# A change to a kernel

A Trainium2 kernel in Tile. Each change is traced through the code before it is run; then its result is given, and at the end why.

## The inputs

From the reference program:

~~~python
D_MODEL = 1024
BATCH = 1
SEQ = 512
DEPTH = 2
EPS = 1e-6
PLE_DIM = 256
D_FF = 2816
CONV_W = 4
HEAD_DIM = 64
LRU_WIDTH = D_MODEL // 4
LRU_BLOCKS = LRU_WIDTH // HEAD_DIM
LRU_BLOCK = LRU_WIDTH // LRU_BLOCKS
LRU_C = 8.0
ATT_WIDTH = D_MODEL // 2
ATT_HEADS = ATT_WIDTH // HEAD_DIM
ATT_KV_HEADS = 2
ATT_GROUP = ATT_HEADS // ATT_KV_HEADS
KV_WIDTH = ATT_KV_HEADS * HEAD_DIM
WINDOW = 128
BLOCK_Q = 128
REL_BUCKETS = 32
REL_MAX_DIST = 128
DN_WIDTH = D_MODEL // 4
DN_HEADS = DN_WIDTH // HEAD_DIM
DN_DK = HEAD_DIM
DN_DV = HEAD_DIM
DN_QK = DN_HEADS * DN_DK
DN_CHUNK = 64
D_MIX = LRU_WIDTH + ATT_WIDTH + DN_WIDTH
IN_SPLITS = (LRU_WIDTH, LRU_WIDTH,
             ATT_WIDTH, KV_WIDTH, KV_WIDTH,
             DN_QK, DN_QK, DN_WIDTH, DN_WIDTH,
             DN_HEADS, DN_HEADS)
D_IN = sum(IN_SPLITS)
kernel_name = "hymba_style_lru_swa_deltanet_macaron"
~~~

The reference program's inputs, by name, type and shape:

~~~text
x: float32 [1, 512, 1024]
p: float32 [2, 1, 512, 256]
ffn1_norm: float32 [2, 1024]
ffn1_w_gate: float32 [2, 1024, 2816]
ffn1_w_up: float32 [2, 1024, 2816]
ffn1_w_down: float32 [2, 2816, 1024]
mix_norm: float32 [2, 1024]
w_in: float32 [2, 1024, 2312]
lru_conv_w: float32 [2, 4, 256]
lru_conv_b: float32 [2, 256]
lru_w_a: float32 [2, 4, 64, 64]
lru_b_a: float32 [2, 256]
lru_w_x: float32 [2, 4, 64, 64]
lru_b_x: float32 [2, 256]
lru_lambda: float32 [2, 256]
attn_sinks: float32 [2, 8]
rel_bias: float32 [32, 8]
dn_conv_w: float32 [2, 4, 768]
dn_a_log: float32 [2, 4]
dn_dt_bias: float32 [2, 4]
dn_norm: float32 [2, 64]
w_out: float32 [2, 1024, 1024]
ffn2_norm: float32 [2, 1024]
ffn2_w_gate: float32 [2, 1024, 2816]
ffn2_w_up: float32 [2, 1024, 2816]
ffn2_w_down: float32 [2, 2816, 1024]
ple_norm: float32 [2, 1024]
ple_w_gate: float32 [2, 1024, 1024]
ple_w_proj: float32 [2, 256, 1024]
final_norm: float32 [1024]
~~~

## The kernel

This version passes the check below. Parts that the changes do not touch are left out, as marked.

~~~python
from contextlib import ExitStack
import numpy as np
import concourse.bass as bass
import concourse.tile as tile
from concourse import mybir
from concourse._compat import with_exitstack
F32 = mybir.dt.float32
F32R = mybir.dt.float32r
I32 = mybir.dt.int32
U32 = mybir.dt.uint32
AF = mybir.ActivationFunctionType
ALU = mybir.AluOpType
PSUM = bass.MemoryType.PSUM
L = 2
S = 512
D = 1024
KD = 8
F = 2816
NF = 22
NT = 4
EPS = 1e-6
NEG = -1.0e30
C_F1, C_MX, C_F2, C_PL = 0, 8, 16, 24
C_LCW, C_LCB, C_LBA, C_LBX, C_LAM = 32, 40, 42, 44, 46
C_DCW = 48
C_DTB, C_ALG, C_SNK, C_DNN = 72, 76, 80, 88
NPAR = 152
K_ID, K_ONE, K_TRI, K_BLK, K_MSK, K_HLF, K_LVL, K_D16, K_B16, K_M16 = 0, 128, 256, 384, 512, 640, 896, 1152, 1168, 1176
NCON = 1178
@with_exitstack
def trunk(ctx: ExitStack, tc: tile.TileContext, a, probe=None):
    nc = tc.nc
    V, A, G, T = nc.vector, nc.scalar, nc.gpsimd, nc.tensor
    def P(name, ap):
        if probe and name in probe:
            nc.sync.dma_start(out=probe[name], in_=ap)
    con = ctx.enter_context(tc.tile_pool(name="con", bufs=1))
    per = ctx.enter_context(tc.tile_pool(name="per", bufs=1))
    wrp = ctx.enter_context(tc.tile_pool(name="wrp", bufs=3))
    whp = ctx.enter_context(tc.tile_pool(name="whp", bufs=2))
    tmp = ctx.enter_context(tc.tile_pool(name="tmp", bufs=2))
    mm = ctx.enter_context(tc.tile_pool(name="mm", bufs=3, space=PSUM))
    sm = ctx.enter_context(tc.tile_pool(name="sm", bufs=3, space=PSUM))
    fl = ctx.enter_context(tc.tile_pool(name="fl", bufs=2, space=PSUM))
    cst = con.tile([128, NCON], F32, name="cst")
    par = con.tile([128, L, NPAR], F32, name="par")
    fin = con.tile([128, KD], F32, name="fin")
    hT = per.tile([128, KD, S], F32, name="hT")
    ident = cst[:, K_ID:K_ID + 128]
    ones = cst[:, K_ONE:K_ONE + 128]
    tri = cst[:, K_TRI:K_TRI + 128]
    blk = cst[:, K_BLK:K_BLK + 128]
# ... lines 53 to 58 left out
    def bc(ap, shape):
        return ap.to_broadcast(shape)
    def weight(src, k, n):
        raw = wrp.tile([128, k, n], F32, tag="wr", name="wr")
        nc.sync.dma_start(out=raw, in_=src)
        hi = whp.tile([128, k, n], F32R, tag="wh", name="wh")
        lo = whp.tile([128, k, n], F32R, tag="wl", name="wl")
        A.activation(out=hi, in_=raw, func=AF.Copy)
        V.tensor_tensor(out=lo, in0=raw, in1=hi.bitcast(F32), op=ALU.subtract)
        return hi, lo
    def split(x, hi, lo, psum=False):
        A.activation(out=hi, in_=x, func=AF.Copy)
        V.tensor_tensor(out=lo, in0=x, in1=hi.bitcast(F32), op=ALU.subtract)
    def mm3(out, wh, wl, xh, xl, start, stop):
        T.matmul(out=out, lhsT=wh, rhs=xh, start=start, stop=False)
        T.matmul(out=out, lhsT=wh, rhs=xl, start=False, stop=False)
        T.matmul(out=out, lhsT=wl, rhs=xh, start=False, stop=stop)
    def rsqrt(v, n, pool, tag):
        y = pool.tile([128, n], F32, tag=tag + "y", name=tag + "y")
        b = pool.tile([128, n], F32, tag=tag + "b", name=tag + "b")
        yi = pool.tile([128, n], I32, tag=tag + "i", name=tag + "i")
        V.tensor_scalar(out=yi, in0=v.bitcast(I32), scalar1=1, scalar2=None,
                        op0=ALU.logical_shift_right)
        V.tensor_scalar(out=y.bitcast(I32), in0=yi, scalar1=-1.0, scalar2=1597463007.0,
                        op0=ALU.mult, op1=ALU.add)
        for _ in range(4):
            V.scalar_tensor_tensor(out=b, in0=y, scalar=-0.5, in1=y, op0=ALU.mult, op1=ALU.mult)
            V.tensor_tensor(out=b, in0=b, in1=v, op=ALU.mult)
            V.scalar_tensor_tensor(out=y, in0=b, scalar=1.5, in1=y, op0=ALU.add, op1=ALU.mult)
        return y
    def log1p(z, n, pool, tag):
        s = pool.tile([128, n], F32, tag=tag + "s", name=tag + "s")
        q = pool.tile([128, n], F32, tag=tag + "q", name=tag + "q")
        r = pool.tile([128, n], F32, tag=tag + "r", name=tag + "r")
# ... lines 93 to 99 left out
        V.scalar_tensor_tensor(out=r, in0=r, scalar=2.0, in1=s, op0=ALU.add, op1=ALU.mult)
        return r
    def softplus(x, n, pool, tag):
        z = pool.tile([128, n], F32, tag=tag + "z", name=tag + "z")
        m = pool.tile([128, n], F32, tag=tag + "m", name=tag + "m")
        V.tensor_scalar(out=m, in0=x, scalar1=0.0, scalar2=None, op0=ALU.max)
        V.scalar_tensor_tensor(out=z, in0=m, scalar=-2.0, in1=x, op0=ALU.mult, op1=ALU.add)
        A.activation(out=z, in_=z, func=AF.Exp)
        r = log1p(z, n, pool, tag)
        V.tensor_tensor(out=r, in0=r, in1=m, op=ALU.add)
        return r
    def operand():
        return ([per.tile([128, S], F32R, tag=f"xh{k}", name=f"xh{k}") for k in range(KD)],
                [per.tile([128, S], F32R, tag=f"xl{k}", name=f"xl{k}") for k in range(KD)])
    class Norm:
        def __init__(self, gain):
            self.gain = gain
            self.acc = per.tile([128, S], F32, tag="acc", name="acc")
            self.xh, self.xl = operand() if gain is not None else (None, None)
        def add(self, k):
            h = hT[:, k, :]
            if self.gain is not None:
                xg = tmp.tile([128, S], F32, tag="xg", name="xg")
                V.tensor_scalar(out=xg, in0=h, scalar1=self.gain[:, k:k + 1], scalar2=None, op0=ALU.mult)
                split(xg, self.xh[k], self.xl[k])
            if k == 0:
                A.activation(out=self.acc, in_=h, func=AF.Square)
            else:
                sq = tmp.tile([128, S], F32, tag="sq", name="sq")
                A.activation(out=sq, in_=h, func=AF.Square)
                G.tensor_tensor(out=self.acc, in0=self.acc, in1=sq, op=ALU.add)
        def finish(self):
            ps = sm.tile([128, NT, 2], F32, tag="sm", name="ssc")
            for t in range(NT):
                T.matmul(out=ps[:, t, :], lhsT=self.acc[:, t * 128:(t + 1) * 128], rhs=ones[:, 0:2],
                         start=True, stop=True)
            v = per.tile([128, NT], F32, tag="nv", name="nv")
            V.tensor_scalar(out=v, in0=ps[:, :, 0], scalar1=1.0 / D, scalar2=EPS, op0=ALU.mult, op1=ALU.add)
            rc = rsqrt(v, NT, per, "n")
            dg = tmp.tile([128, S], F32, tag="sq", name="dg")
            for t in range(NT):
                V.tensor_scalar(out=dg[:, t * 128:(t + 1) * 128], in0=ident, scalar1=rc[:, t:t + 1],
                                scalar2=None, op0=ALU.mult)
            pr = sm.tile([128, S], F32, tag="sm", name="prow")
            T.matmul(out=pr, lhsT=ones, rhs=dg, start=True, stop=True)
            rb = per.tile([128, S], F32, tag="rb", name="rb")
            A.activation(out=rb, in_=pr, func=AF.Copy)
            return rc, rb
    def ffn(l, which, norm, gain):
        xh, xl = norm.xh, norm.xl
        with tc.tile_pool(name="ffn", bufs=1) as fp, tc.tile_pool(name="fft", bufs=2) as ft:
            ah = fp.tile([128, NF, S], F32R, name="ah")
            al = fp.tile([128, NF, S], F32R, name="al")
            rb = None
            for f in range(NF):
                gh, gl = weight(a[f"g{which}"][l, f], KD, 128)
                pg = mm.tile([128, S], F32, tag="mm", name="pg")
                for k in range(KD):
                    mm3(pg, gh[:, k, :], gl[:, k, :], xh[k], xl[k], k == 0, k == KD - 1)
                if rb is None:
                    _, rb = norm.finish()
                uh, ul = weight(a[f"u{which}"][l, f], KD, 128)
                pu = mm.tile([128, S], F32, tag="mm", name="pu")
                for k in range(KD):
                    mm3(pu, uh[:, k, :], ul[:, k, :], xh[k], xl[k], k == 0, k == KD - 1)
                gs = ft.tile([128, S], F32, tag="gs", name="gs")
                V.tensor_tensor(out=gs, in0=pg, in1=rb, op=ALU.mult)
                th = ft.tile([128, S], F32, tag="th", name="th")
                A.activation(out=th, in_=gs, func=AF.Tanh, scale=0.5)
                V.scalar_tensor_tensor(out=th, in0=th, scalar=1.0, in1=gs, op0=ALU.add, op1=ALU.mult)
                V.tensor_tensor(out=gs, in0=th, in1=pu, op=ALU.mult)
                split(gs, ah[:, f, :], al[:, f, :])
            nxt = Norm(gain)
            for d in range(KD):
                pd = mm.tile([128, S], F32, tag="mm", name="pd")
                for f0, n in ((0, 8), (8, 8), (16, 6)):
                    dh, dl = weight(a[f"d{which}"][l, d][:, f0:f0 + n, :], n, 128)
                    for f in range(n):
                        mm3(pd, dh[:, f, :], dl[:, f, :], ah[:, f0 + f, :], al[:, f0 + f, :],
                            f0 + f == 0, f0 + f == NF - 1)
                dt = ft.tile([128, S], F32, tag="gs", name="dt")
                V.scalar_tensor_tensor(out=dt, in0=pd, scalar=0.25, in1=rb, op0=ALU.mult, op1=ALU.mult)
                V.tensor_tensor(out=hT[:, d, :], in0=hT[:, d, :], in1=dt, op=ALU.add)
                nxt.add(d)
        return nxt
    def mixer(l, norm, gain):
        xh, xl = norm.xh, norm.xl
        pl = par[:, l, :]
        with ExitStack() as es:
            tp = es.enter_context(tc.tile_pool(name="tp", bufs=1))
            dp = es.enter_context(tc.tile_pool(name="dp", bufs=28))
            ap_ = es.enter_context(tc.tile_pool(name="ap", bufs=1))
            st = {}
            def d2(shape, name):
                return dp.tile(shape, F32, tag="d", name=name)
            class Pair:
                def __init__(self, shape, name):
                    self.t = [d2([128, 2] + shape, f"{name}{i}") for i in range(2)]
                def __getitem__(self, t):
                    return self.t[t // 2][:, t % 2]
            def small(name, n=16, **kw):
                return tp.tile([128, n], F32, tag=name, name=name, **kw)
            def proj(i):
                wh, wl = weight(a["wi"][l, i], KD, 128)
                ps = mm.tile([128, S], F32, tag="mm", name="pp")
                for k in range(KD):
                    mm3(ps, wh[:, k, :], wl[:, k, :], xh[k], xl[k], k == 0, k == KD - 1)
                if "rb" not in st:
                    st["rc"], st["rb"] = norm.finish()
                return ps
            def conv_in(ps):
                xs = d2([128, 3 + S], "xs")
                V.memset(xs[:, 0:3], 0.0)
                V.tensor_tensor(out=xs[:, 3:], in0=ps, in1=st["rb"], op=ALU.mult)
                return xs
            def conv(xs, y, w, bias=None):
                if bias is None:
                    V.tensor_scalar(out=y, in0=xs[:, 0:S], scalar1=w[:, 0:1], scalar2=None, op0=ALU.mult)
                else:
                    V.tensor_scalar(out=y, in0=xs[:, 0:S], scalar1=w[:, 0:1], scalar2=bias,
                                    op0=ALU.mult, op1=ALU.add)
                for j in range(1, 4):
                    V.scalar_tensor_tensor(out=y, in0=xs[:, j:j + S], scalar=w[:, j:j + 1], in1=y,
                                           op0=ALU.mult, op1=ALU.add)
            lx, lg = [], []
            for i in range(2):
                lx.append(conv_in(proj(11 + i)))
            for i in range(2):
                gl = d2([128, S], "gl")
                V.tensor_tensor(out=gl, in0=proj(13 + i), in1=st["rb"], op=ALU.mult)
                lg.append(gl)
            s2 = []
            def dnconv(i):
                xs = conv_in(proj(i))
                y = d2([128, S], "cy")
                conv(xs, y, pl[:, C_DCW + 4 * i:C_DCW + 4 * i + 4])
                th = d2([128, S], "th")
                A.activation(out=th, in_=y, func=AF.Tanh, scale=0.5)
                V.scalar_tensor_tensor(out=y, in0=th, scalar=1.0, in1=y, op0=ALU.add, op1=ALU.mult)
                s2.append(y)
            for i in range(4):
                dnconv(i)
            ptm = [(sm if t < 2 else fl).tile([128, 392], F32, tag="sm" if t < 2 else "fl", name="ptm") for t in range(NT)]
            for q in range(4):
                wh, wl = weight(a["wt"][l, q], 2, 392)
                for t in range(NT):
                    for k2 in range(2):
# ... lines 247 to 251 left out
                        T.matmul(out=ptm[t], lhsT=xls, rhs=wh[:, k2, :], start=False, stop=(k == KD - 1))
            rc = st["rc"]
            rch = small("rch", NT)
            V.tensor_scalar(out=rch, in0=rc, scalar1=0.5, scalar2=None, op0=ALU.mult)
            dnn = small("dnn", 64)
            V.tensor_scalar(out=dnn, in0=pl[:, C_DNN:C_DNN + 64], scalar1=0.5, scalar2=None, op0=ALU.mult)
            zz = Pair([256], "zz")
            vat = ap_.tile([128, NT, 128], F32, tag="vat", name="vat")
            ba = tp.tile([128, NT, 8], F32, name="ba")
            for t in range(NT):
                V.tensor_scalar(out=ba[:, t, :], in0=ptm[t][:, 384:392], scalar1=rc[:, t:t + 1],
                                scalar2=None, op0=ALU.mult)
                V.tensor_scalar(out=vat[:, t, :], in0=ptm[t][:, 256:384], scalar1=rc[:, t:t + 1],
                                scalar2=None, op0=ALU.mult)
                zt = small("zt", 256)
                A.activation(out=zt, in_=ptm[t][:, 0:256], func=AF.Tanh, scale=rch[:, t:t + 1])
                V.tensor_scalar(out=zz[t], in0=ptm[t][:, 0:256], scalar1=rc[:, t:t + 1],
                                scalar2=None, op0=ALU.mult)
                V.scalar_tensor_tensor(out=zz[t], in0=zt, scalar=1.0, in1=zz[t], op0=ALU.add, op1=ALU.mult)
                z3 = zz[t].rearrange("p (h e) -> p h e", h=4)
                G.tensor_tensor(out=z3, in0=z3, in1=dnn.unsqueeze(1).to_broadcast([128, 4, 64]), op=ALU.mult)
            def v3(x):
                return x.rearrange("p (t h) -> p t h", t=NT)
            beta = small("beta")
            A.activation(out=v3(beta), in_=ba[:, :, 0:4], func=AF.Tanh, scale=0.5)
# ... lines 277 to 287 left out
            pc = sm.tile([128, 4, 16], F32, tag="sm", name="pc")
# ... lines 289 to 298 left out
            egl = tp.tile([128, 2, 16], F32, name="egl")
# ... lines 300 to 303 left out
            ss = tp.tile([128, NT, 8], F32, name="ss")
            for t in range(NT):
                pt = sm.tile([128, 4, 128], F32, tag="sm", name="pt")
                for j in range(4):
                    T.transpose(out=pt[:, j, :], in_=s2[j][:, t * 128:(t + 1) * 128], identity=ident)
                k = d2([128, S], "ktm")
                A.activation(out=k, in_=pt.rearrange("p j d -> p (j d)"), func=AF.Copy)
                sq = d2([128, S], "sqk")
                G.tensor_tensor(out=sq, in0=k, in1=k, op=ALU.mult)
                V.tensor_reduce(out=ss[:, t, :], in_=sq.rearrange("p (a d) -> p a d", d=64),
                                axis=mybir.AxisListType.X, op=ALU.add)
                ktm.append(k)
            V.tensor_scalar(out=ss, in0=ss, scalar1=4.0 * EPS, scalar2=None, op0=ALU.add)
            rk = rsqrt(ss.rearrange("p t a -> p (t a)"), 32, tp, "l")
# ... lines 318 to 320 left out
            for t in range(NT):
                pv = sm.tile([128, 2, 128], F32, tag="sm", name="pv")
# ... lines 323 to 326 left out
            LT, TM, TT = [], [], []
            LTA = tp.tile([128, NT, 4, 128], F32, name="LTA")
# ... lines 329 to 332 left out
            for t in range(NT):
# ... lines 334 to 336 left out
                pt = sm.tile([128, 4, 128], F32, tag="sm", name="pt")
                for j in range(4):
                    T.transpose(out=pt[:, j, :], in_=ktm[t][:, j * 128:(j + 1) * 128], identity=ident)
                qk = d2([128, 2, 2, 128], "qk")
                A.activation(out=qk.rearrange("p c s i -> p (c s) i"), in_=pt, func=AF.Copy)
                tg = d2([128, 4, 128], "tg")
                V.tensor_tensor(out=tg, in0=tri.unsqueeze(1).to_broadcast([128, 4, 128]),
                                in1=g[:, 4 * t:4 * t + 4].unsqueeze(2).to_broadcast([128, 4, 128]), op=ALU.mult)
                R = sm.tile([128, 4, 128], F32, tag="sm", name="R")
                T.matmul(out=R.rearrange("p h i -> p (h i)"), lhsT=ones, rhs=tg.rearrange("p h i -> p (h i)"),
                         start=True, stop=True)
                DT = d2([128, 4, 128], "DT")
# ... lines 349 to 362 left out
                for hh in range(2):
                    r0 = 64 * hh
                    pk = sm.tile([128, 2, 2, 128], F32, tag="sm", name="pk")
# ... lines 366 to 376 left out
                for dst, cf in ((kg, eg), (kd, cd)):
                    G.tensor_tensor(out=dst[t].rearrange("p (h c) d -> p h c d", h=2), in0=kv,
                                    in1=cf[:, 4 * t:4 * t + 4].rearrange("p (h c) -> p h c", h=2).unsqueeze(3)
                                    .to_broadcast([128, 2, 2, 64]), op=ALU.mult)
                LT.append(lt)
            l32 = d2([128, 16, 32], "l32")
            for q in range(4):
                rs = slice(32 * q, 32 * q + 32)
# ... lines 385 to 392 left out
            for i in range(15, 0, -1):
                row = small("row", 256, bufs=2)[:, 0:16 * i].rearrange("p (u j) -> p u j", u=16)
                V.stream_shuffle(out=row, in_=l16[:, :, 0:i], mask=[16 * (q // 16) + i for q in range(32)])
                V.tensor_tensor(out=row, in0=row, in1=x16[:, :, i:i + 1].to_broadcast([128, 16, i]), op=ALU.mult)
                V.tensor_tensor(out=x16[:, :, 0:i], in0=x16[:, :, 0:i], in1=row, op=ALU.subtract)
            for t in range(NT):
                tm = d2([128, 4, 128], "TM")
                V.tensor_tensor(out=tm.rearrange("p h (b j) -> p h b j", b=8),
                                in0=x16[:, 4 * t:4 * t + 4, :].unsqueeze(2).to_broadcast([128, 4, 8, 16]),
                                in1=cst[:, K_B16:K_B16 + 8].unsqueeze(1).unsqueeze(3).to_broadcast([128, 4, 8, 16]),
                                op=ALU.mult)
                ti = d2([128, 4, 128], "TT")
                V.transpose(out=ti.rearrange("p h i -> p (h i)"), in_=tm.rearrange("p h i -> p (h i)"))
                TM.append(tm)
                TT.append(ti)
            def level(t, j):
                lm = cst[:, K_LVL + 128 * j:K_LVL + 128 * j + 128].bitcast(U32).unsqueeze(1).to_broadcast([128, 4, 128])
                pp = sm.tile([128, 4, 128], F32, tag="sm", name="pinv")
                for h in range(4):
                    T.matmul(out=pp[:, h, :], lhsT=LT[t][:, h, :], rhs=TM[t][:, h, :], start=True, stop=True)
                pn = d2([128, 4, 128], "pn")
                A.activation(out=pn, in_=pp, func=AF.Copy, scale=-1.0)
                pq = sm.tile([128, 4, 128], F32, tag="sm", name="pinv")
                if j == 0:
# ... lines 417 to 429 left out
            for t in range(NT):
                pu = sm.tile([128, 4, 64], F32, tag="sm", name="pu")
# ... lines 432 to 435 left out
                pw = sm.tile([128, 2, 128], F32, tag="sm", name="pw")
# ... lines 437 to 443 left out
            for n in range(8):
# ... lines 445 to 448 left out
                else:
                    vn = small("vn", 256, bufs=2).rearrange("p (h e) -> p h e", h=4)
                    for hh in range(2):
                        ps = sm.tile([128, 2, 64], F32, tag="sm", name="p1")
                        for c in range(2):
                            T.matmul(out=ps[sl, c, :], lhsT=wT[t][64 * hh:64 * hh + 64, c, sl],
                                     rhs=prev[64 * hh:64 * hh + 64, c, :], start=True, stop=True)
                        V.tensor_tensor(out=vn[sl, 2 * hh:2 * hh + 2, :], in0=uu[t][sl, 2 * hh:2 * hh + 2, :],
                                        in1=ps[sl], op=ALU.subtract)
                if n < 7:
                    p2 = sm.tile([128, 2, 64], F32, tag="sm", name="p2")
                    for h in range(4):
                        r0 = 64 * (h // 2)
                        T.matmul(out=p2[r0:r0 + 64, h % 2, :], lhsT=kd[t][sl, h, :], rhs=vn[sl, h, :],
                                 start=True, stop=True)
                    cur = small("S", 128, bufs=3).rearrange("p (c e) -> p c e", c=2)
                    if prev is None:
                        A.activation(out=cur, in_=p2, func=AF.Copy)
                    else:
                        sd = small("Sd", 128, bufs=2).rearrange("p (c e) -> p c e", c=2)
                        for hh in range(2):
                            rs = slice(64 * hh, 64 * hh + 64)
# ... lines 471 to 476 left out
                p3 = sm.tile([128, 4, 64], F32, tag="sm", name="p3")
# ... lines 478 to 481 left out
                else:
                    oi = small("ointer", 256, bufs=2).rearrange("p (h e) -> p h e", h=4)
                    for hh in range(2):
                        p4 = sm.tile([128, 2, 64], F32, tag="sm", name="p4")
# ... lines 486 to 493 left out
                ot = oo[t]
                sq = small("osq", 256).rearrange("p (h e) -> p h e", h=4)
                G.tensor_tensor(out=sq, in0=ot, in1=ot, op=ALU.mult)
                ov = small("ov", 4, bufs=2)
                V.tensor_reduce(out=ov, in_=sq, axis=mybir.AxisListType.X, op=ALU.add)
                V.tensor_scalar(out=ov, in0=ov, scalar1=1.0 / 64, scalar2=EPS, op0=ALU.mult, op1=ALU.add)
                ro = rsqrt(ov, 4, tp, "o")
                V.tensor_tensor(out=ot, in0=ot, in1=ro.unsqueeze(2).to_broadcast([128, 4, 64]), op=ALU.mult)
                V.tensor_tensor(out=ot, in0=ot, in1=zz[t].rearrange("p (h e) -> p h e", h=4), op=ALU.mult)
            qa = [ap_.tile([128, S], F32, tag=f"qa{i}", name=f"qa{i}") for i in range(4)]
            ka = ap_.tile([128, S], F32, tag="ka", name="ka")
            for i in range(4):
                V.scalar_tensor_tensor(out=qa[i], in0=proj(6 + i), scalar=0.125, in1=st["rb"],
                                       op0=ALU.mult, op1=ALU.mult)
            V.tensor_tensor(out=ka, in0=proj(10), in1=st["rb"], op=ALU.mult)
            yh, yl = operand()
            sl_ = small("sl_", 2)
            V.tensor_scalar(out=sl_, in0=pl[:, C_LAM:C_LAM + 2], scalar1=-1.0, scalar2=None, op0=ALU.mult)
            lsp = softplus(sl_, 2, tp, "lr")
            lsp2 = small("lsp2", 2)
            V.tensor_scalar(out=lsp2, in0=lsp, scalar1=-8.0, scalar2=None, op0=ALU.mult)
            V.tensor_scalar(out=lsp, in0=lsp, scalar1=4.0, scalar2=None, op0=ALU.mult)
            nb = small("nb", 4)
            V.tensor_scalar(out=nb[:, 0:2], in0=pl[:, C_LBA:C_LBA + 2], scalar1=-1.0, scalar2=None, op0=ALU.mult)
            V.tensor_scalar(out=nb[:, 2:4], in0=pl[:, C_LBX:C_LBX + 2], scalar1=0.5, scalar2=None, op0=ALU.mult)
            lw = d2([128, 2, 2, 128], "lw")
            nc.sync.dma_start(out=lw, in_=a["lw"][l])
            def lt_(name):
                return d2([128, S], name)
            for i in range(2):
                xr = lt_("xr")
                conv(lx[i], xr, pl[:, C_LCW + 4 * i:C_LCW + 4 * i + 4], pl[:, C_LCB + i:C_LCB + i + 1])
                pr = fl.tile([128, S], F32, tag="fl", name="pr")
                T.matmul(out=pr, lhsT=lw[:, 0, i, :], rhs=xr, start=True, stop=True)
                pi = fl.tile([128, S], F32, tag="fl", name="pi")
                T.matmul(out=pi, lhsT=lw[:, 1, i, :], rhs=xr, start=True, stop=True)
                r = lt_("r")
                A.activation(out=r, in_=pr, func=AF.Exp, scale=-1.0, bias=nb[:, i:i + 1])
                V.tensor_scalar(out=r, in0=r, scalar1=1.0, scalar2=None, op0=ALU.add)
                V.reciprocal(out=r, in_=r)
                ti = lt_("ti")
                A.activation(out=ti, in_=pi, func=AF.Tanh, scale=0.5, bias=nb[:, 2 + i:3 + i])
                V.scalar_tensor_tensor(out=xr, in0=ti, scalar=1.0, in1=xr, op0=ALU.add, op1=ALU.mult)
                tm = lt_("tm")
                A.activation(out=tm, in_=r, func=AF.Tanh, scale=lsp[:, i:i + 1])
                r1 = ti
                A.activation(out=r1, in_=r, func=AF.Exp, scale=lsp2[:, i:i + 1])
                V.tensor_scalar(out=r1, in0=r1, scalar1=0.5, scalar2=0.5, op0=ALU.mult, op1=ALU.add)
                sq = lt_("sqt")
                A.activation(out=sq, in_=tm, func=AF.Sqrt)
                V.scalar_tensor_tensor(out=tm, in0=tm, scalar=1.0, in1=r1, op0=ALU.add, op1=ALU.mult)
                V.scalar_tensor_tensor(out=r1, in0=tm, scalar=2.0, in1=r1, op0=ALU.subtract, op1=ALU.mult)
                V.tensor_scalar(out=r, in0=r1, scalar1=-2.0, scalar2=-1.0, op0=ALU.mult, op1=ALU.add)
                V.scalar_tensor_tensor(out=xr, in0=r1, scalar=-1.0, in1=xr, op0=ALU.mult, op1=ALU.mult)
                V.tensor_tensor(out=xr, in0=sq, in1=xr, op=ALU.mult)
                V.tensor_tensor_scan(out=sq, data0=r, data1=xr, initial=0.0, op0=ALU.mult, op1=ALU.add)
                gl, g2 = lg[i], tm
                A.activation(out=g2, in_=gl, func=AF.Square)
                V.tensor_scalar(out=g2, in0=g2, scalar1=0.044715, scalar2=1.0, op0=ALU.mult, op1=ALU.add)
                V.tensor_tensor(out=g2, in0=g2, in1=gl, op=ALU.mult)
                A.activation(out=g2, in_=g2, func=AF.Tanh, scale=0.7978845608028654)
                V.scalar_tensor_tensor(out=gl, in0=g2, scalar=1.0, in1=gl, op0=ALU.add, op1=ALU.mult)
                V.scalar_tensor_tensor(out=gl, in0=sq, scalar=0.5, in1=gl, op0=ALU.mult, op1=ALU.mult)
                split(gl, yh[i], yl[i])
            bia = ap_.tile([128, 8, 256], F32, tag="bia", name="bia")
            nc.sync.dma_start(out=bia, in_=a["bias"])
            snk = pl[:, C_SNK:C_SNK + 8]
            for n in range(NT):
                lo = 0 if n else 128
                kc = (n - 1) * 128 + lo
                e = ap_.tile([128, 8, 256], F32, tag="e", name="e")
                mx = small("mx", 8, bufs=2)
                for gq in range(0, 4, 2):
                    for kv in range(2):
                        r0 = 64 * kv
                        sc = fl.tile([128, 2, 256], F32, tag="fl", name="sc")
# ... lines 570 to 572 left out
                        for i in range(2):
                            h = 4 * kv + gq + i
                            V.tensor_tensor_reduce(out=e[:, h, lo:256], in0=sc[:, i, lo:256],
                                                   in1=bia[:, h, lo:256], op0=ALU.add, op1=ALU.max,
                                                   scale=1.0, scalar=-3.0e38, accum_out=mx[:, h:h + 1])
                nm = small("nm", 8, bufs=2)
                V.tensor_tensor(out=mx, in0=mx, in1=snk, op=ALU.max)
                V.tensor_scalar(out=nm, in0=mx, scalar1=-1.0, scalar2=None, op0=ALU.mult)
                es_ = small("es", 8, bufs=2)
                V.tensor_tensor(out=es_, in0=snk, in1=mx, op=ALU.subtract)
                A.activation(out=es_, in_=es_, func=AF.Exp)
                dn = small("dn", 8, bufs=2)
                for h in range(8):
                    A.activation(out=e[:, h, lo:256], in_=e[:, h, lo:256], func=AF.Exp, bias=nm[:, h:h + 1],
# ... lines 587 to 592 left out
                po = mm.tile([128, S], F32, tag="mm", name="po")
                for kv in range(2):
                    for b in ((1, 0) if n else (0,)):
                        cs = 128 * (1 - b)
                        pt = fl.tile([128, 4, 128], F32, tag="fl", name="ptr")
                        for i in range(4):
                            T.transpose(out=pt[:, i, :], in_=e[:, 4 * kv + i, cs:cs + 128], identity=ident)
                        pT = ap_.tile([128, S], F32, tag="pT", name="pT", bufs=2)
# ... lines 601 to 606 left out
            for t in range(NT):
                py = sm.tile([128, 2, 128], F32, tag="sm", name="py")
# ... lines 609 to 612 left out
                for c in range(2):
                    split(py[:, c, :], yh[6 + c][:, cs], yl[6 + c][:, cs])
            nxt = Norm(gain)
            for ks in (range(0, 6), range(6, 8)):
                for d in range(KD):
                    wh, wl = weight(a["wo"][l, d][:, ks[0]:ks[-1] + 1, :], len(ks), 128)
                    ps = mm.tile([128, S], F32, tag="mm", name="pwo")
                    for i, k in enumerate(ks):
                        mm3(ps, wh[:, i, :], wl[:, i, :], yh[k], yl[k], i == 0, k == ks[-1])
                    V.tensor_tensor(out=hT[:, d, :], in0=hT[:, d, :], in1=ps, op=ALU.add)
                    if ks[-1] == KD - 1:
                        nxt.add(d)
        return nxt
    def ple(l, norm, gain):
        xh, xl = norm.xh, norm.xl
        with tc.tile_pool(name="ple", bufs=2) as pp, tc.tile_pool(name="ple1", bufs=1) as p1:
            pt = p1.tile([128, 2, S], F32, name="pt")
            nc.sync.dma_start(out=pt, in_=a["p"][l])
            ph = p1.tile([128, 2, S], F32R, name="ph")
            pl_ = p1.tile([128, 2, S], F32R, name="pl_")
            split(pt, ph, pl_)
            rb = None
            pj = p1.tile([128, KD, S], F32, name="pj")
            for d0 in range(0, KD, 4):
                wh, wl = weight(a["pp"][l, d0 // 4], 2 * 4, 128)
                for dd in range(4):
                    ps = mm.tile([128, S], F32, tag="mm", name="ppj")
                    for k in range(2):
                        mm3(ps, wh[:, 4 * k + dd, :], wl[:, 4 * k + dd, :], ph[:, k, :], pl_[:, k, :], k == 0, k == 1)
                    A.activation(out=pj[:, d0 + dd, :], in_=ps, func=AF.Copy, scale=0.5)
            for d in range(KD):
                wh, wl = weight(a["pg"][l, d], KD, 128)
                ps = mm.tile([128, S], F32, tag="mm", name="ppg")
                for k in range(KD):
                    mm3(ps, wh[:, k, :], wl[:, k, :], xh[k], xl[k], k == 0, k == KD - 1)
                if rb is None:
                    _, rb = norm.finish()
                gs = pp.tile([128, S], F32, tag="gs", name="gs")
                V.tensor_tensor(out=gs, in0=ps, in1=rb, op=ALU.mult)
                A.activation(out=gs, in_=gs, func=AF.Tanh, scale=0.5)
                V.scalar_tensor_tensor(out=gs, in0=gs, scalar=1.0, in1=pj[:, d, :], op0=ALU.add, op1=ALU.mult)
                V.tensor_tensor(out=hT[:, d, :], in0=hT[:, d, :], in1=gs, op=ALU.add)
            nxt = Norm(gain)
            for d in range(KD):
                nxt.add(d)
        return nxt
    norm = Norm(par[:, 0, C_F1:C_F1 + 8])
    for k in range(KD):
        norm.add(k)
    for l in range(L):
        pl = par[:, l, :]
        norm = ffn(l, 1, norm, pl[:, C_MX:C_MX + 8])
        if l == 0:
            P("h1", hT)
        norm = mixer(l, norm, pl[:, C_F2:C_F2 + 8])
        if l == 0:
            P("h2", hT)
        norm = ffn(l, 2, norm, pl[:, C_PL:C_PL + 8])
        if l == 0:
            P("h3", hT)
        norm = ple(l, norm, par[:, l + 1, C_F1:C_F1 + 8] if l + 1 < L else None)
        if l == 0:
            P("h4", hT)
    _, rb = norm.finish()
    with tc.tile_pool(name="out", bufs=4) as op:
        for k in range(KD):
            o = op.tile([128, S], F32, tag="o", name="o")
            V.scalar_tensor_tensor(out=o, in0=hT[:, k, :], scalar=fin[:, k:k + 1], in1=rb,
                                   op0=ALU.mult, op1=ALU.mult)
            nc.sync.dma_start(out=a["out"][:, k, :], in_=o)
def constants():
    c = np.zeros((128, NCON), np.float32)
    i = np.arange(128)
    k, m = i[:, None], i[None, :]
    same = (k // 64) == (m // 64)
    c[:, K_ID:K_ID + 128] = np.eye(128)
    c[:, K_ONE:K_ONE + 128] = 1.0
# ... lines 690 to 701 left out
    c[:, K_M16:K_M16 + 2] = (k // 16) % 2 == np.arange(2)
    return c
def rel_buckets():
    import jax
    import jax.numpy as jnp
    import math
    with jax.default_device(jax.devices("cpu")[0]):
        dist = jnp.arange(128)
        large = 16 + (jnp.log(jnp.maximum(dist, 1).astype(jnp.float32) / 16) / math.log(128 / 16) * 16).astype(jnp.int32)
        large = jnp.minimum(large, 31)
        return np.asarray(jnp.where(dist < 16, dist, large))
def layout(i):
    i = {k: np.asarray(v) for k, v in i.items()}
    def cols(v):
        return v.reshape(-1, 128).T
    o = {}
    o["x"] = i["x"][0].reshape(S, KD, 128).transpose(2, 1, 0)
# ... lines 719 to 727 left out
    o["pg"] = i["ple_w_gate"].reshape(L, KD, 128, KD, 128).transpose(0, 3, 2, 1, 4)
    o["pp"] = i["ple_w_proj"].reshape(L, 2, 128, 2, 4, 128).transpose(0, 3, 2, 1, 4, 5).reshape(L, 2, 128, 8, 128)
    LX, LG, AQ, AK, AV, DQ, DK, DV, DZ, DB, DA = 0, 256, 512, 1024, 1152, 1280, 1536, 1792, 2048, 2304, 2308
    h = np.arange(64)
    def dn(base, c):
        return np.concatenate([base + 64 * c + h, base + 64 * (c + 2) + h])
    tiles = [dn(DK, 0), dn(DQ, 0), dn(DK, 1), dn(DQ, 1), dn(DV, 0), dn(DV, 1)]
    tiles += [np.concatenate([AQ + 64 * g + h, AQ + 64 * (g + 4) + h]) for g in range(4)]
# ... lines 736 to 758 left out
    o["cst"] = constants()
    lw = np.zeros((L, 128, 2, 2, 128), np.float32)
    for gi, n in enumerate(("lru_w_a", "lru_w_x")):
        for t in range(2):
            for b in range(2):
                lw[:, 64 * b:64 * b + 64, gi, t, 64 * b:64 * b + 64] = i[n][:, 2 * t + b]
    o["lw"] = lw
    dist = 128 + np.arange(128)[:, None] - np.arange(256)[None, :]
    band = (dist >= 0) & (dist < 128)
    bias = i["rel_bias"][rel_buckets()[np.clip(dist, 0, 127)]]
    o["bias"] = np.where(band[:, :, None], bias, np.float32(NEG)).transpose(0, 2, 1)
    return {k: np.ascontiguousarray(v, dtype=np.float32) for k, v in o.items()}
def kernel(**inputs):
    import concourse.bacc as bacc
    from concourse.bass_utils import run_bass_kernel_spmd
    arrays = layout(inputs)
    nc = bacc.Bacc("TRN2", target_bir_lowering=False, num_devices=1)
    feed, aps = {}, {}
    for n, v in arrays.items():
        feed[f"in_{n}_dram"] = v
        aps[n] = nc.dram_tensor(f"in_{n}_dram", v.shape, mybir.dt.from_np(v.dtype), kind="ExternalInput").ap()
    aps["out"] = nc.dram_tensor("out_0_dram", (128, KD, S), F32, kind="ExternalOutput").ap()
    with tile.TileContext(nc) as tc:
        trunk(tc, aps)
    r = run_bass_kernel_spmd(nc, [feed], core_ids=[0])
    o = np.asarray(r.results[0]["out_0_dram"])
    return np.ascontiguousarray(o.transpose(2, 1, 0).reshape(1, S, D))
~~~

## The check

Each version is built for the chip and then run in the instruction-level simulator with its race detector on. The run must end, and the outputs must be finite and agree with the reference within bounds. A version can fail by a data race, a semaphore race, a deadlock, NaN or inf, wrong values, a read of memory that it has not written, or a refusal by the build. The simulator fills memory that was never written with NaN and refuses most reads of bytes that still belong to an earlier tile. Tile gives a tile its slot at its first write; tiles of one tag take their slots in the order in which the code first writes them, while other ready work may be reordered; a deadlock over slots is found when the kernel is built.

## Change 1, to the kernel above

~~~diff
--- before.py
+++ after.py
@@ -38,7 +38,6 @@
     per = ctx.enter_context(tc.tile_pool(name="per", bufs=1))
     wrp = ctx.enter_context(tc.tile_pool(name="wrp", bufs=3))
     whp = ctx.enter_context(tc.tile_pool(name="whp", bufs=2))
-    tmp = ctx.enter_context(tc.tile_pool(name="tmp", bufs=2))
     mm = ctx.enter_context(tc.tile_pool(name="mm", bufs=3, space=PSUM))
     sm = ctx.enter_context(tc.tile_pool(name="sm", bufs=3, space=PSUM))
     fl = ctx.enter_context(tc.tile_pool(name="fl", bufs=2, space=PSUM))
@@ -116,19 +115,19 @@
             self.gain = gain
             self.acc = per.tile([128, S], F32, tag="acc", name="acc")
             self.xh, self.xl = operand() if gain is not None else (None, None)
-        def add(self, k):
+        def add(self, k, t512):
             h = hT[:, k, :]
             if self.gain is not None:
-                xg = tmp.tile([128, S], F32, tag="xg", name="xg")
+                xg = t512("xg")
                 V.tensor_scalar(out=xg, in0=h, scalar1=self.gain[:, k:k + 1], scalar2=None, op0=ALU.mult)
                 split(xg, self.xh[k], self.xl[k])
             if k == 0:
                 A.activation(out=self.acc, in_=h, func=AF.Square)
             else:
-                sq = tmp.tile([128, S], F32, tag="sq", name="sq")
+                sq = t512("sq")
                 A.activation(out=sq, in_=h, func=AF.Square)
                 G.tensor_tensor(out=self.acc, in0=self.acc, in1=sq, op=ALU.add)
-        def finish(self):
+        def finish(self, t512):
             ps = sm.tile([128, NT, 2], F32, tag="sm", name="ssc")
             for t in range(NT):
                 T.matmul(out=ps[:, t, :], lhsT=self.acc[:, t * 128:(t + 1) * 128], rhs=ones[:, 0:2],
@@ -136,7 +135,7 @@
             v = per.tile([128, NT], F32, tag="nv", name="nv")
             V.tensor_scalar(out=v, in0=ps[:, :, 0], scalar1=1.0 / D, scalar2=EPS, op0=ALU.mult, op1=ALU.add)
             rc = rsqrt(v, NT, per, "n")
-            dg = tmp.tile([128, S], F32, tag="sq", name="dg")
+            dg = t512("sq")
             for t in range(NT):
                 V.tensor_scalar(out=dg[:, t * 128:(t + 1) * 128], in0=ident, scalar1=rc[:, t:t + 1],
                                 scalar2=None, op0=ALU.mult)
@@ -151,13 +150,15 @@
             ah = fp.tile([128, NF, S], F32R, name="ah")
             al = fp.tile([128, NF, S], F32R, name="al")
             rb = None
+            def t512(name):
+                return ft.tile([128, S], F32, tag=name, name=name)
             for f in range(NF):
                 gh, gl = weight(a[f"g{which}"][l, f], KD, 128)
                 pg = mm.tile([128, S], F32, tag="mm", name="pg")
                 for k in range(KD):
                     mm3(pg, gh[:, k, :], gl[:, k, :], xh[k], xl[k], k == 0, k == KD - 1)
                 if rb is None:
-                    _, rb = norm.finish()
+                    _, rb = norm.finish(t512)
                 uh, ul = weight(a[f"u{which}"][l, f], KD, 128)
                 pu = mm.tile([128, S], F32, tag="mm", name="pu")
                 for k in range(KD):
@@ -180,18 +181,21 @@
                 dt = ft.tile([128, S], F32, tag="gs", name="dt")
                 V.scalar_tensor_tensor(out=dt, in0=pd, scalar=0.25, in1=rb, op0=ALU.mult, op1=ALU.mult)
                 V.tensor_tensor(out=hT[:, d, :], in0=hT[:, d, :], in1=dt, op=ALU.add)
-                nxt.add(d)
+                nxt.add(d, t512)
         return nxt
     def mixer(l, norm, gain):
         xh, xl = norm.xh, norm.xl
         pl = par[:, l, :]
         with ExitStack() as es:
             tp = es.enter_context(tc.tile_pool(name="tp", bufs=1))
-            dp = es.enter_context(tc.tile_pool(name="dp", bufs=28))
+            dp = es.enter_context(tc.tile_pool(name="dp", bufs=24))
+            lp = es.enter_context(tc.tile_pool(name="lp", bufs=8))
             ap_ = es.enter_context(tc.tile_pool(name="ap", bufs=1))
             st = {}
             def d2(shape, name):
                 return dp.tile(shape, F32, tag="d", name=name)
+            def d5(name):
+                return d2([128, S], name)
             class Pair:
                 def __init__(self, shape, name):
                     self.t = [d2([128, 2] + shape, f"{name}{i}") for i in range(2)]
@@ -205,10 +209,10 @@
                 for k in range(KD):
                     mm3(ps, wh[:, k, :], wl[:, k, :], xh[k], xl[k], k == 0, k == KD - 1)
                 if "rb" not in st:
-                    st["rc"], st["rb"] = norm.finish()
+                    st["rc"], st["rb"] = norm.finish(d5)
                 return ps
-            def conv_in(ps):
-                xs = d2([128, 3 + S], "xs")
+            def conv_in(ps, pool, tag):
+                xs = pool.tile([128, 3 + S], F32, tag=tag, name="xs")
                 V.memset(xs[:, 0:3], 0.0)
                 V.tensor_tensor(out=xs[:, 3:], in0=ps, in1=st["rb"], op=ALU.mult)
                 return xs
@@ -223,14 +227,14 @@
                                            op0=ALU.mult, op1=ALU.add)
             lx, lg = [], []
             for i in range(2):
-                lx.append(conv_in(proj(11 + i)))
+                lx.append(conv_in(proj(11 + i), lp, "l"))
             for i in range(2):
-                gl = d2([128, S], "gl")
+                gl = lp.tile([128, S], F32, tag="l", name="gl")
                 V.tensor_tensor(out=gl, in0=proj(13 + i), in1=st["rb"], op=ALU.mult)
                 lg.append(gl)
             s2 = []
             def dnconv(i):
-                xs = conv_in(proj(i))
+                xs = conv_in(proj(i), dp, "d")
                 y = d2([128, S], "cy")
                 conv(xs, y, pl[:, C_DCW + 4 * i:C_DCW + 4 * i + 4])
                 th = d2([128, S], "th")
@@ -516,10 +520,10 @@
             nb = small("nb", 4)
             V.tensor_scalar(out=nb[:, 0:2], in0=pl[:, C_LBA:C_LBA + 2], scalar1=-1.0, scalar2=None, op0=ALU.mult)
             V.tensor_scalar(out=nb[:, 2:4], in0=pl[:, C_LBX:C_LBX + 2], scalar1=0.5, scalar2=None, op0=ALU.mult)
-            lw = d2([128, 2, 2, 128], "lw")
+            lw = lp.tile([128, 2, 2, 128], F32, tag="l", name="lw")
             nc.sync.dma_start(out=lw, in_=a["lw"][l])
             def lt_(name):
-                return d2([128, S], name)
+                return lp.tile([128, S], F32, tag="l", name=name)
             for i in range(2):
                 xr = lt_("xr")
                 conv(lx[i], xr, pl[:, C_LCW + 4 * i:C_LCW + 4 * i + 4], pl[:, C_LCB + i:C_LCB + i + 1])
@@ -621,7 +625,7 @@
                         mm3(ps, wh[:, i, :], wl[:, i, :], yh[k], yl[k], i == 0, k == ks[-1])
                     V.tensor_tensor(out=hT[:, d, :], in0=hT[:, d, :], in1=ps, op=ALU.add)
                     if ks[-1] == KD - 1:
-                        nxt.add(d)
+                        nxt.add(d, d5)
         return nxt
     def ple(l, norm, gain):
         xh, xl = norm.xh, norm.xl
@@ -632,6 +636,8 @@
             pl_ = p1.tile([128, 2, S], F32R, name="pl_")
             split(pt, ph, pl_)
             rb = None
+            def t512(name):
+                return pp.tile([128, S], F32, tag=name, name=name)
             pj = p1.tile([128, KD, S], F32, name="pj")
             for d0 in range(0, KD, 4):
                 wh, wl = weight(a["pp"][l, d0 // 4], 2 * 4, 128)
@@ -646,7 +652,7 @@
                 for k in range(KD):
                     mm3(ps, wh[:, k, :], wl[:, k, :], xh[k], xl[k], k == 0, k == KD - 1)
                 if rb is None:
-                    _, rb = norm.finish()
+                    _, rb = norm.finish(t512)
                 gs = pp.tile([128, S], F32, tag="gs", name="gs")
                 V.tensor_tensor(out=gs, in0=ps, in1=rb, op=ALU.mult)
                 A.activation(out=gs, in_=gs, func=AF.Tanh, scale=0.5)
@@ -654,11 +660,12 @@
                 V.tensor_tensor(out=hT[:, d, :], in0=hT[:, d, :], in1=gs, op=ALU.add)
             nxt = Norm(gain)
             for d in range(KD):
-                nxt.add(d)
+                nxt.add(d, t512)
         return nxt
     norm = Norm(par[:, 0, C_F1:C_F1 + 8])
-    for k in range(KD):
-        norm.add(k)
+    with tc.tile_pool(name="in", bufs=4) as ip:
+        for k in range(KD):
+            norm.add(k, lambda n: ip.tile([128, S], F32, tag=n, name=n))
     for l in range(L):
         pl = par[:, l, :]
         norm = ffn(l, 1, norm, pl[:, C_MX:C_MX + 8])
@@ -673,8 +680,8 @@
         norm = ple(l, norm, par[:, l + 1, C_F1:C_F1 + 8] if l + 1 < L else None)
         if l == 0:
             P("h4", hT)
-    _, rb = norm.finish()
     with tc.tile_pool(name="out", bufs=4) as op:
+        _, rb = norm.finish(lambda n: op.tile([128, S], F32, tag="o", name=n))
         for k in range(KD):
             o = op.tile([128, S], F32, tag="o", name="o")
             V.scalar_tensor_tensor(out=o, in0=hT[:, k, :], scalar=fin[:, k:k + 1], in1=rb,
~~~

### Trace

1. The hunks in order.
   - Pool `tmp` (tags `xg` and `sq`, 2 slots each, 2048 B per slot) is removed.
   - `Norm.add` and `Norm.finish` take an allocator `t512`, used for `xg`, `sq` and the former `dg`.
   - `ffn` defines `t512` on `ft` (2 slots per tag) and passes it to `finish` and `add`.
   - `mixer`: `dp` goes from 28 to 24 slots, new pool `lp` has 8 slots, and `d5` allocates [128, 512] from tag `d`.
   - `proj` calls `norm.finish(d5)`; `conv_in` takes a pool and a tag.
   - `lx` and `gl` move to `lp` tag `l`; `dnconv` keeps its `xs` on `dp` tag `d`.
   - `lw` and every `lt_` tile move to `lp` tag `l`.
   - The mixer's closing `nxt.add` uses `d5`.
   - `ple` defines `t512` on `pp`; the initial norm uses pool `in` with 4 slots per tag; the last `finish` uses pool `out`, tag `o`.

2. Names and callers. `add` is called in `ffn`, `mixer`, `ple` and the opening loop, and each call now passes an allocator. `finish` is called in `ffn`, `proj`, `ple` and at the end, likewise. `d5` is defined before `proj` runs. In `ffn` and `ple`, `t512` is defined before its first call. No call keeps the old signature.

3. `dg = t512("sq")`: who writes it before `T.matmul(out=pr, lhsT=ones, rhs=dg...)`? The four `V.tensor_scalar` writes cover columns 0–127, 128–255, 256–383 and 384–511. In the mixer its slot may be 515 columns wide, but the tile is [128, 512]. All 512 columns are written, so this closes.

4. Lifetimes across pool scopes. `finish` returns `rc` and `rb`, both from `per`, and the `xh`, `xl` and `acc` of a `Norm` are also in `per`. Only `xg`, `sq` and `dg` sit in scoped pools, and none is read after its own call. In the final block, `o` tiles and `dg` share tag `o` with 4 slots; `dg` is dead after the `pr` matmul, which precedes the first `o`. No stale read arises here.

5. Engines and operands. `xg`, `sq` and `dg` stay SBUF F32 tiles on the same instructions. The GpSimd add `G.tensor_tensor(out=self.acc, in0=self.acc, in1=sq...)` still touches only SBUF. `lw` as `lhsT` remains an SBUF F32 tile. Nothing becomes illegal.

6. Space in the mixer, in bytes per partition, with 32 B padding.
   - `con`: 4736 + 1216 + 32 = 5984.
   - `per`: 16384 + 2048 + 32768 + 32 + 2048 + 96 = 53376.
   - `wrp`: 3 × 4096 = 12288. `whp`: 4 × 4096 = 16384.
   - `ap_`: 2048 + 8192 + 2048 + 8192 + 8192 + 4096 = 32768.
   - `dp`: 24 × 2080 = 49920. `lp`: 8 × 2080 = 16640.
   - `tp`, printed tiles only: LTA 8192, with the rest about 12544, so 20736.
   - Sum: 208096, against roughly 212992 (208 KiB, the usable figure on the Trainium skill's SBUF page).
   
   The left-out `tp` tiles cannot be added. The old total by the same count was 208096 − 66560 + 58240 + 8192 = 207968, so growth is 128 B. An overflow would need the unseen tiles to end within 128 B of the limit, which the printed lines do not show.

7. Space elsewhere. `ffn`: 88032 + 90112 for `ah` and `al` + 8192 + 8192 = 194528, which fits. `ple` is far smaller. The `in` pool is 16384 B while no other scoped pool is open.

8. Does tag `d` with 24 slots lose room in the middle of the mixer? Before, `lx` (2) and `gl` (2) held four of the 28 slots from the projections to the LRU section, leaving 24 for the rest. Now those four live in `lp` and 24 remain for the rest. The added `dg` comes at the first `proj`, when no other `d` tile is live, and is dead after `pr`. The added `xg` and `sq` come after the attention code and are each freed by `split` or the GpSimd add. Parts of the DeltaNet body are left out, but the count available to it is unchanged.

9. Does tag `l` with 8 slots hold the LRU section? First writes in code order are: `lx0`, `lx1`, `gl0`, `gl1`, `lw`, then for i = 0 `xr`, `r`, `ti`, `tm`, `sqt`, then for i = 1 the same five.
   - After the projections: `lx0`, `lx1`, `gl0`, `gl1`. Four used.
   - `lw` by DMA: five.
   - `xr` is first written by `conv(lx[0], xr, ...)`: six. After that conv, `lx0` has no further reader: five.
   - `r` (Exp from `pr`): six. `ti` (Tanh from `pi`): seven.
   - `tm` from `A.activation(out=tm, in_=r, func=AF.Tanh, ...)`: eight.
   
   The live set is `lx1`, `gl0`, `gl1`, `lw`, `xr`, `r`, `ti`, `tm`.

10. `A.activation(out=sq, in_=tm, func=AF.Sqrt)` is the first write of `sqt` and needs a ninth slot. Can one of the eight be freed without it?
    - `tm`: this Sqrt reads it, and `tm` is reused later as `g2`. Held.
    - `ti` is `r1`. Its last readers come after `V.scalar_tensor_tensor(out=tm, in0=tm, scalar=1.0, in1=r1...)`, which overwrites `tm` and so must follow the Sqrt's read. Held.
    - `xr`: `V.tensor_tensor(out=xr, in0=sq, in1=xr...)` needs `sq`. Held.
    - `r`: `data0=r` in the scan that writes `sq`. Held.
    - `gl0`: its last use multiplies by `sq` and is then split. Held.
    - `gl1`: read only in trip i = 1. Held.
    - `lx1` and `lw`: last used by the conv and matmuls of i = 1. That conv first writes a new `xr` of tag `l`, which itself needs a slot and is placed after `sqt`.

11. Could reordering rescue it? Running trip i = 1 early needs its own `xr`, a tag `l` tile, before `lx1` is finished with. Tag order forbids it, and no slot is free for it either. Delaying `tm` does not help, since the Sqrt needs `tm` written. Every release waits, directly or through data, on a tile that waits for a slot. The whole LRU section is printed, so no unseen line frees a slot.

12. Why the old pool coped: by this point `lw` and the `lt_` tiles drew on the 28 shared slots, where DeltaNet tiles had finished. The new pool reserves eight slots for a peak of nine, counting five temporaries plus `lx1`, `gl0`, `gl1` and `lw`.

13. Weighing. The slot cycle at `sqt` in the first mixer is certain on every schedule and is met at the build. The space growth of 128 B is a possible but unsupported refusal. Races and stale reads were not found. The forecast is that slot allocation finds a deadlock on tag `l`.

Verdict before the run: it deadlocks (chance of passing: 3 in 100).

### Result

The version deadlocked.

~~~text
DeadlockException: Deadlock detected!
Tile wh_4703 (needed by I-4705, InstActivation from kernel.py::65) is waiting for a slot of tag 'wh' (without tag= or offset=, a tile's tag is its name) of pool 'whp' (bufs=2); all of that tag's slots are held by wh_4651, wh_4677.
Tile sqt_4214 (needed by I-4215, InstActivation from kernel.py::547) is waiting for a slot of tag 'l' of pool 'lp' (bufs=8); all of that tag's slots are held by gl_2637, gl_2670, lw_4192, r_4203, ti_4207, tm_4210, xr_4194, xs_2634.
Tile wr_4779 (needed by I-4780, InstDMACopy from kernel.py::62) is waiting for a slot of tag 'wr' (without tag= or offset=, a tile's tag is its name) of pool 'wrp' (bufs=3); all of that tag's slots are held by wr_4701, wr_4727, wr_4753.
If the tiles on a line above must be live at the same time, raise bufs= for their tag or give some of them another tag.
  line 788, in kernel: with tile.TileContext(nc) as tc:
~~~

## Trying a fix

Steps 9 and 10 found it: sqt_4214 needs a ninth slot of tag l while lw_4192, xs_2634, two gl, xr, r, ti and tm hold all 8. Moving only lw back to tag d avoids enlarging lp; the wh and wr waits are likely consequences.

~~~diff
--- before.py
+++ after.py
@@ -521,5 +521,5 @@
             V.tensor_scalar(out=nb[:, 0:2], in0=pl[:, C_LBA:C_LBA + 2], scalar1=-1.0, scalar2=None, op0=ALU.mult)
             V.tensor_scalar(out=nb[:, 2:4], in0=pl[:, C_LBX:C_LBX + 2], scalar1=0.5, scalar2=None, op0=ALU.mult)
-            lw = lp.tile([128, 2, 2, 128], F32, tag="l", name="lw")
+            lw = d2([128, 2, 2, 128], "lw")
             nc.sync.dma_start(out=lw, in_=a["lw"][l])
             def lt_(name):
~~~

Without lw the peak on tag l is lx1, gl0, gl1, xr, r, ti, tm and sqt: exactly 8. Trip i = 1 holds at most 7. On tag d, lw is first written after the DeltaNet tiles, most of which are likely finished by then, so one of 24 slots should be free. No space is added, but the 128 B growth of the mixer remains, with unseen tp tiles; that refusal seems unlikely. Chance of passing: 91 in 100.

The patched version passed the check.

The run confirms that eight slots of tag `l` suffice once `lw` leaves it, and that 24 slots of tag `d` carry `lw`; the patched version was not run on a chip. The patch cures the fault. It gives up one line of the move: `lw` again takes its place in tag `d` behind the DeltaNet tiles. `bufs=9` for `lp` would give the ninth slot too, but its 2080 B do not fit in the mixer once the left-out `tp` tiles are counted. The forecast guessed at left-out lines for `d` and `tp`.

## Why change 1 failed

The deciding rule is a settled fact of Tile: tiles of one tag share its slots and are first written in code order, so a first write with every slot held waits for a release. Here each release comes after that write. Before the change, `lw` and the `lt_` tiles drew on the 28 shared slots of tag `d`, where DeltaNet tiles had likely finished.

On a chip. The build stops while the instructions are being ordered, so no program exists and nothing reaches a chip.

The trace in hindsight. The forecast was right. Steps 9 and 10 decided it, and step 11 closes the escape by reordering. Recounts of steps 6 and 7 give 208096, 207968 and 194528 again. Step 12's "DeltaNet tiles had finished" and step 8's sufficiency of 24 slots rest partly on left-out lines. The patched version passed with 24 `d` slots and `lw` among their users, which bears out step 8. It also settles the space doubt of step 6: its pools `dp` and `lp` have the failing version's sizes, so the growth of 128 B fits.

To carry over. When tiles move from a large shared tag into a smaller pool, count at every first write of the new tag the tile being written and the tiles whose last use cannot come before that write, including those waiting for the next loop trip, and compare the highest count with `bufs`. A tile whose last use needs neither that write nor a later one of the tag only makes the write wait.
